# A change to a kernel

A Trainium2 kernel in Tile. Each change is traced through the code before it is run; then its result is given, and at the end why.

## The inputs

From the reference program:

~~~python
D_MODEL = 1024
BATCH = 1
SEQ = 512
DEPTH = 1
CTX_LEN = 256
GRID_W = 64
EPS = 1e-6
MIX_WIDTH = D_MODEL
GLA_WIDTH = MIX_WIDTH // 2
DIFF_WIDTH = MIX_WIDTH - GLA_WIDTH
GLA_HEADS = 4
GLA_DV = GLA_WIDTH // GLA_HEADS
GLA_DK = GLA_DV // 2
GLA_QK = GLA_HEADS * GLA_DK
GLA_GATE_RANK = 16
GLA_GATE_NORM = 16.0
GLA_CHUNK = 64
DIFF_HEADS = 4
DIFF_DV = DIFF_WIDTH // DIFF_HEADS
DIFF_DH = DIFF_DV // 2
ROPE_BASE = 10000.0
ROPE_AXIS_DIM = DIFF_DH // 2
Q_BLOCK = 128
FFN_HIDDEN = ((8 * D_MODEL // 3 + 255) // 256) * 256
IN_SIZES = (GLA_QK, GLA_QK, GLA_WIDTH, GLA_WIDTH, 2 * GLA_GATE_RANK, DIFF_WIDTH, DIFF_WIDTH, DIFF_WIDTH)
W_IN_COLS = sum(IN_SIZES)
CHUNK = 64
D_FF = 2816
A_HEADS = 8
A_HEAD_DIM = 64
A_Q_W = A_HEADS * A_HEAD_DIM
IDX_HEADS = 8
IDX_DIM = 64
TOPK_MAX = 256
B_HEADS = 8
QK_NOPE = 64
QK_ROPE = 32
V_DIM = 64
Q_LORA = 384
KV_LORA = 256
B_V_W = B_HEADS * V_DIM
ROPE_THETA = 10000.0
NUM_BUCKETS = 32
MAX_DISTANCE = 128
IN_COLS = sum(IN_SIZES_2)
def setup_inputs(seed=0):
    out = dict(first_inputs(seed))
    for name, value in second_inputs(seed + 1).items():
        if name != "x":
            out[name + "_2"] = value
    return out
def setup_inputs(seed=0):
    import zlib
    import numpy as np
    out = dict(_drawn_inputs(seed))
    spreads = {}
    factors = {'b_mod': 3.929,
     'norm1_g': 8.0,
     'gla_gate_bias': 8.0,
     'gla_norm_g': 8.0,
     'diff_q_norm_g': 8.0,
     'diff_k_norm_g': 8.0,
     'diff_lambda_q': 8.0,
     'diff_lambda_k': 8.0,
     'diff_norm_g': 36.022,
     'norm2_g': 8.0,
     'b_ada_2': 4.072,
     'g_ffn1_2': 8.0,
     'g_mix_2': 7.828,
     'g_cq_2': 8.0,
     'w_uq_2': 3.414,
     'g_ckv_2': 8.0,
     'w_uk_2': 3.861,
     'rel_bias_2': 20.722,
     'g_ffn2_2': 7.447}
    for name, (base, spread) in spreads.items():
        noise = np.random.default_rng([zlib.crc32(name.encode()), seed]).standard_normal(out[name].shape)
        drawn = base * np.exp(spread * noise) if base else spread * noise
        out[name] = __import__('jax').numpy.asarray(drawn.astype(out[name].dtype))
    for name, factor in factors.items():
        out[name] = (out[name] * factor).astype(out[name].dtype)
    return out
~~~

## The kernel

This version passes the check below. Parts that the changes do not touch are left out, as marked.

~~~python
from contextlib import ExitStack
from itertools import islice
import numpy as np
import concourse.bass as bass
import concourse.tile as tile
from concourse import mybir
from concourse._compat import with_exitstack
F32 = mybir.dt.float32
F32R = mybir.dt.float32r
BF16 = mybir.dt.bfloat16
I32 = mybir.dt.int32
U8 = mybir.dt.uint8
AF = mybir.ActivationFunctionType
ALU = mybir.AluOpType
AX = mybir.AxisListType
NT = 512
NCX = 256
KD = 8
EPS = 1e-6
BIG = 1.0e30
TAKEN = -3.0e38
LEVELS = (64, 32, 16, 8, 4, 2, 1)
GROUPS = ((0, 8), (8, 7), (15, 7))
NHID = 22
NA, NE, ND = 14, 4, 20
PG, PB, PC = 2, 4, 2
def _bucket_steps():
    n_at = list(range(0, 8)) + [8, 12, 16, 23, 32, 46, 64, 91]
    order, steps = [15], [-float(1 << 30)]
    for b in range(14, -1, -1):
        order.append(b)
        steps.append(-(n_at[b + 1] - 1.0))
    for b in range(1, 16):
        order.append(16 + b)
        steps.append(float(n_at[b]))
    return order, steps
# ... lines 37 to 45 left out
    row, col = (t // 64).astype(np.float32), (t % 64).astype(np.float32)
# ... lines 47 to 74 left out
_CONST_A = ("ident", "perm", "dmask", "freq", "steps", "q4mask")
def _feat(v):
    v = np.asarray(v)
    v = v.reshape(v.shape[:-1] + (v.shape[-1] // 128, 128))
    return np.moveaxis(v, -1, 0)
def _rows(w, kt):
    w = np.asarray(w)
    m = w.shape[1] // 128
    return np.ascontiguousarray(w.reshape(kt, 128, m, 128).transpose(2, 1, 0, 3)).reshape(m, 128, kt * 128)
def _modw(w):
    w = np.asarray(w)
    n = w.shape[1] // 1024
    return np.ascontiguousarray(w.reshape(8, 128, n, 8, 4, 32).transpose(2, 0, 1, 4, 3, 5)).reshape(n, 8, 128, 1024)
_SMALLS = (
# ... lines 89 to 92 left out
def pack(inp):
# ... lines 94 to 111 left out
    order, _ = _bucket_steps()
# ... lines 113 to 118 left out
    sm["rb"] = np.tile(rb, (4, 1))
    sm["rb_prev"] = np.tile(rp, (4, 1))
# ... lines 121 to 136 left out
    def tokw(v, per):
        kt, n = v.shape[0] // 128, v.shape[1]
        return np.ascontiguousarray(v.reshape(kt // per, per, 128, n).transpose(0, 2, 1, 3)).reshape(kt // per, 128, per * n)
# ... lines 140 to 147 left out
    def ffn(a, b, name):
        t = _rows(a, 8)
        out[name + "_in"] = np.ascontiguousarray(t.reshape(2, NHID, 128, 1024).transpose(1, 2, 0, 3)).reshape(NHID, 128, 2048)
        for i, (k0, n) in enumerate(GROUPS):
            out[f"{name}_out{i}"] = _rows(b[k0 * 128:(k0 + n) * 128], n)
# ... lines 153 to 170 left out
def kernel_body(ctx: ExitStack, tc: tile.TileContext, A: dict, out: bass.AP, dbg=None):
    nc = tc.nc
    V, SC, PE, GP = nc.vector, nc.scalar, nc.tensor, nc.gpsimd
    const = ctx.enter_context(tc.tile_pool(name="const", bufs=1))
    sp = ctx.enter_context(tc.tile_pool(name="s", bufs=1))
    sq_p = ctx.enter_context(tc.tile_pool(name="sq", bufs=5))
    wr = ctx.enter_context(tc.tile_pool(name="wr", bufs=3))
    wh = ctx.enter_context(tc.tile_pool(name="wh", bufs=4))
    wl = ctx.enter_context(tc.tile_pool(name="wl", bufs=4))
    dram = ctx.enter_context(tc.tile_pool(name="dram", bufs=1, space=bass.MemoryType.DRAM))
    tiny = ctx.enter_context(tc.tile_pool(name="tiny", bufs=12))
    ps_p = ctx.enter_context(tc.tile_pool(name="ps", bufs=1, space=bass.MemoryType.PSUM))
    def S(name, dt=F32):
        return sp.tile([128, 1024], dt, tag="a", name=name, bufs=NA)
    def E(name, dt=F32):
        return sp.tile([128, 1024], dt, tag="e", name=name, bufs=NE)
    def D(name, dt=F32):
        return sp.tile([128, 1024], dt, tag="d", name=name, bufs=ND)
    def SQ(name):
        return sq_p.tile([128, 256], F32, tag="sq", name=name)
    def T(name, n=4, dt=F32):
        t = tiny.tile([128, 16], dt, tag="t", name=name)
        return t[:, :n]
    def M(name, n=8):
        t = tiny.tile([128, 16], F32, tag="m", name=name, bufs=8)
        return t[:, :n]
    def G(name="g"):
        return ps_p.tile([128, 512], F32, tag="g", name=name, bufs=PG)
    def B(name="a"):
        return ps_p.tile([128, 512], F32, tag="b", name=name, bufs=PB)
    def C(name="c"):
        return ps_p.tile([128, 512], F32, tag="c", name=name, bufs=PC)
    def see(name, ap):
        if dbg is not None and name in dbg:
            nc.sync.dma_start(out=dbg[name], in_=ap)
    c3 = const.tile([128, 24], F32, name="c3")
    nc.scalar.dma_start(out=c3, in_=A["c3"])
    widths = {"ident": 128, "perm": 128, "dmask": 32, "freq": 16, "steps": 1, "q4mask": 32}
    ca = const.tile([128, sum(widths.values())], F32, name="ca")
# ... lines 210 to 215 left out
    smalls = const.tile([128, sum(w for _, w in _SMALLS)], F32, name="smalls")
# ... lines 217 to 222 left out
    def x_tiles(src, queue):
        xs[:] = [D(f"x{i}") for i in range(4)]
        for i in range(4):
            queue.dma_start(out=xs[i], in_=src[:, 2 * i:2 * i + 2, :])
    def xk(k):
        return xs[k // 2][:, (k % 2) * 512:(k % 2) * 512 + 512]
# ... lines 229 to 232 left out
    ones = const.tile([128, 128], F32, name="ones")
    V.memset(ones, 1.0)
    csil = const.tile([128, 24], F32, name="csil")
    SC.activation(csil, c3, AF.Silu)
    modx = const.tile([128, 48], F32, name="modx")
    modc = const.tile([128, 16], F32, name="modc")
    mod2 = const.tile([128, 72], F32, name="mod2")
    def mod_raw(src):
        raw = wr.tile([128, 1024], F32, tag="raw", name="raw")
        nc.sync.dma_start(out=raw, in_=src)
        return raw
    def mod_close(ps, dst, bias):
        t = SQ("modt")
        q8 = lambda a: a.rearrange("p (q r) -> p q r", r=32)
        V.tensor_tensor(q8(t), q8(ps), cs["dmask"].unsqueeze(1).to_broadcast([128, 8, 32]), op=ALU.mult)
        r = T("modr", 8)
        V.tensor_reduce(r, q8(t), axis=AX.X, op=ALU.add)
        V.tensor_tensor(dst, r, bias, op=ALU.add)
    def mod_mm(p, lhsT, src, first, last):
        for g in range(4):
            PE.matmul(p[32 * g:32 * g + 32, :256], lhsT=lhsT, rhs=src[:, 256 * g:256 * g + 256],
                      start=first, stop=last, tile_position=(0, 32 * g))
    def mod_vec(src, ci, dst, bias, pool=False):
        acc = D("macc")
        for k in range(KD):
# ... lines 258 to 271 left out
    def load_w(src, n):
        raw = wr.tile([128, 1024], F32, tag="raw", name="raw")
        nc.sync.dma_start(out=raw[:, :n], in_=src)
        hi = wh.tile([128, 1024], F32R, tag="hi", name="hi")
        lo = wl.tile([128, 1024], F32R, tag="lo", name="lo")
        SC.copy(hi[:, :n], raw[:, :n])
        V.tensor_tensor(lo[:, :n], raw[:, :n], hi[:, :n].bitcast(F32), op=ALU.subtract)
        return hi, lo
    def mm3(ps, whi, wlo, xh, xl, first, last):
        PE.matmul(ps, lhsT=whi, rhs=xh, start=first, stop=False)
        PE.matmul(ps, lhsT=whi, rhs=xl, start=False, stop=False)
        PE.matmul(ps, lhsT=wlo, rhs=xh, start=False, stop=last)
    def mul(w, kt, ps, f, mc=128):
        hi, lo = w
        for k in range(kt):
            c = slice(k * mc, k * mc + mc)
            xh, xl = f(k)
            mm3(ps, hi[:, c], lo[:, c], xh, xl, k == 0, k == kt - 1)
    def half(f, hf):
        return lambda k: tuple(a[:, hf * 256:hf * 256 + 256] for a in f(k))
    def proj(src, kt, jobs):
        w = load_w(src, kt * 128)
        for ps, f in jobs:
            mul(w, kt, ps, f)
    def proj_halves(srcs, kt, outs, f):
        ws = [load_w(s, kt * 128) for s in srcs]
        for hf in range(2):
            for k in range(kt):
                c = slice(k * 128, k * 128 + 128)
                xh, xl = half(f, hf)(k)
                for (hi, lo), ps in zip(ws, outs):
                    mm3(ps[:, hf * 256:hf * 256 + 256], hi[:, c], lo[:, c], xh, xl, k == 0, k == kt - 1)
    def proj_tok(src, kt, per, n, toks):
        us = [load_w(src[u], per * n) for u in range(kt // per)]
        for f, evac in toks:
            ps = G("ptok")
            for k in range(kt):
                xh, xl = f(k)
                hi, lo = us[k // per]
                c = slice((k % per) * n, (k % per) * n + n)
                PE.matmul(ps[:, :n], lhsT=xh, rhs=hi[:, c], start=k == 0, stop=False)
                PE.matmul(ps[:, :n], lhsT=xh, rhs=lo[:, c], start=False, stop=False)
                PE.matmul(ps[:, :n], lhsT=xl, rhs=hi[:, c], start=False, stop=k == kt - 1)
            evac(ps[:, :n])
            yield
    def emit(*gens):
        for g in gens:
            for _ in g:
                pass
    def chain(*gens):
        for g in gens:
            yield from g
    def step(g, n):
        for _ in islice(g, n):
            pass
# ... lines 327 to 340 left out
    def split(dst_hi, dst_lo, src):
        SC.copy(dst_hi, src)
        V.tensor_tensor(dst_lo, src, dst_hi.bitcast(F32), op=ALU.subtract)
    def rsq(v, n):
        y, t = T("rsy", n), T("rst", n)
        V.tensor_scalar(y.bitcast(I32), v.bitcast(I32), -0.5, 1597463007.0, op0=ALU.mult, op1=ALU.add)
        for _ in range(3):
            V.scalar_tensor_tensor(t, y, -0.5, y, op0=ALU.mult, op1=ALU.mult)
            V.tensor_tensor(t, t, v, op=ALU.mult)
            V.scalar_tensor_tensor(y, t, 1.5, y, op0=ALU.add, op1=ALU.mult)
        return y
    def norm_factor(src, name):
        acc = SQ("nacc")
        for k in range(KD):
            if k == 0:
                SC.activation(acc, src(k), AF.Square)
            else:
                sq = SQ("nsq")
                SC.activation(sq, src(k), AF.Square)
                V.tensor_tensor(acc, acc, sq, op=ALU.add)
        ps = B("nps")
        for t in range(2):
            PE.matmul(ps[:, t:t + 1], lhsT=acc[:, t * 128:t * 128 + 128], rhs=ones[:, 0:1], start=True, stop=True)
        v = T("nv", 2)
        V.tensor_scalar(v, ps[:, 0:2], 1.0 / 1024, EPS, op0=ALU.mult, op1=ALU.add)
        y = rsq(v, 2)
        dg = SQ("ndg")
        V.tensor_tensor(dg.rearrange("p (t i) -> p t i", t=2), ident.unsqueeze(1).to_broadcast([128, 2, 128]),
                        y.unsqueeze(2).to_broadcast([128, 2, 128]), op=ALU.mult)
        pr = B("nbc")
        PE.matmul(pr[:, :256], lhsT=ones, rhs=dg, start=True, stop=True)
        return pr[:, :256]
    def modulated(ks, src, r, gs, sh, dst):
        for k in ks:
            t = SQ("mt")
            V.scalar_tensor_tensor(t, src(k), gs[:, k:k + 1], r, op0=ALU.mult, op1=ALU.mult)
            hi, lo = dst(k)
            SC.activation(hi, t, AF.Identity, bias=sh[:, k:k + 1])
            V.scalar_tensor_tensor(lo, t, sh[:, k:k + 1], hi.bitcast(F32), op0=ALU.add, op1=ALU.subtract)
    def gains(g, scale, name):
        t = const.tile([128, 8], F32, name=name)
        V.scalar_tensor_tensor(t, scale, 1.0, g, op0=ALU.add, op1=ALU.mult)
        return t
    def pair(t):
        return t[:, 0:512], t[:, 512:1024]
    def xh_(hf):
        return lambda k: xk(k)[:, hf * 256:hf * 256 + 256]
    def norm_x(g, scale, sh, name):
        h, gs = [], []
        def go(hf):
            if not h:
                gs.append(gains(g, scale, name))
                h.extend(D(f"h{k}", F32R) for k in range(KD))
            r = norm_factor(xh_(hf), f"r{hf}")
            modulated(range(KD), xh_(hf), r, gs[0], sh, half(lambda k: pair(h[k]), hf))
        return (lambda k: pair(h[k])), go
    def add_out(ps, m, gate, hf=None):
        x = xk(m) if hf is None else xh_(hf)(m)
        V.scalar_tensor_tensor(x, ps, gate[:, m:m + 1], x, op0=ALU.mult, op1=ALU.add)
    def out_gemm(srcs, kt, f2, gate, after, halves=False):
        if not halves:
            for m in range(KD):
                if m < 4 or after is None:
                    ps = G("dn")
                    proj(srcs[m], kt, [(ps, f2(None))])
                    add_out(ps, m, gate)
        else:
            for m in range(4):
                w = load_w(srcs[m], kt * 128)
                ps = G("dn")
                for hf in range(2):
                    mul(w, kt, ps[:, hf * 256:hf * 256 + 256], f2(hf))
                add_out(ps, m, gate)
        if after is not None:
            ms = range(4, KD)
            ws = [load_w(srcs[m], kt * 128) for m in ms]
            for hf in range(2):
                for m, w in zip(ms, ws):
                    ps = B("dn")
                    mul(w, kt, ps[:, :256], f2(hf))
                    add_out(ps[:, :256], m, gate, hf)
                after(hf)
    def by_half(f):
        return lambda hf: f if hf is None else half(f, hf)
    background = []
    def bg():
        while background:
            try:
                next(background[0])
                return
            except StopIteration:
                background.pop(0)
    def ffn(name, h, gate, after):
        for gi, (k0, n) in enumerate(GROUPS):
            hid = []
            for i in range(n):
# ... lines 437 to 454 left out
                for _ in range((2 * (i > 2), 3, 2)[gi]):
                    bg()
            out_gemm(A[f"{name}_out{gi}"], n, by_half(lambda k: pair(hid[k])), gate, after if gi == 2 else None)
    gs_c = const.tile([128, 8], F32, name="gs_c")
    gs_1 = const.tile([128, 8], F32, name="gs_1")
    hx = [D(f"hx{k}", F32R) for k in range(KD)]
    hcp = [D(f"hc{k}", F32R) for k in range(4)]
    hx_k = lambda k: pair(hx[k])
    def hc_k(k):
        b = (k % 2) * 512
        return hcp[k // 2][:, b:b + 256], hcp[k // 2][:, b + 256:b + 512]
    ctx_k = lambda k: cT[k // 4][:, (k % 4) * 256:(k % 4) * 256 + 256]
    facs = [norm_factor(ctx_k, "rc")] + [norm_factor(xh_(hf), "rx") for hf in range(2)]
    fsb = []
    for i, f in enumerate(facs):
        t = SQ(f"fac{i}")
        V.tensor_copy(t, f)
        fsb.append(t)
    for hq in range(2):
        pv = [G("modp") for _ in range(2)]
        for k in range(KD):
            raw = mod_raw(A["w_mod0"][hq, k])
            for v in range(2):
                PE.matmul(pv[v][0:2], lhsT=csil[:, k:16:8], rhs=raw[:, v * 512:v * 512 + 512], start=k == 0, stop=k == KD - 1)
        row = S("mrow")
        for v in range(2):
            (SC.copy if v else V.tensor_copy)(row[0:2, v * 512:v * 512 + 512], pv[v][0:2])
        pt = B("mrT")
        for i in range(8):
# ... lines 484 to 493 left out
        for hf in range(2):
# ... lines 495 to 497 left out
    c4 = lambda t: t.rearrange("p (c i) -> p c i", i=128)
# ... lines 499 to 508 left out
    nbias = const.tile([128, 4], F32, name="nbias")
# ... lines 510 to 520 left out
        V.tensor_scalar(t, u, 30.0, None, op0=ALU.min)
# ... lines 522 to 524 left out
        SC.activation(t, t, AF.Ln, bias=1.0)
    for t, u in zip(ga, gu):
        V.tensor_tensor(u, u, t, op=ALU.max)
    cf, eb, cec = S("cf"), S("eb"), S("cec")
    tb = const.tile([128, 8], F32, name="tb")
# ... lines 530 to 537 left out
    V.tensor_tensor(eb, eb, gu[1], op=ALU.subtract)
# ... lines 539 to 543 left out
        ps, pc = G(), G()
# ... lines 545 to 548 left out
        ps = G()
        proj(A["w_fm"][2 + m], KD, [(ps, hx_k)])
        SC.activation(gq[:, m * 512:m * 512 + 512], ps, AF.Copy, scale=0.125)
    def tok_k(t):
        if t < 2:
            return lambda k: tuple(a[:, t * 128:t * 128 + 128] for a in hc_k(k))
        return lambda k: tuple(a[:, (t - 2) * 128:(t - 2) * 128 + 128] for a in hx_k(k))
    def tok_store(dst):
        def put(t):
            return lambda ps: SC.copy(dst[t // 2][:, (t % 2) * 512:(t % 2) * 512 + 512], ps)
        return [(tok_k(t), put(t)) for t in range(6)]
# ... lines 560 to 563 left out
    dec = const.tile([128, 16], F32, name="dec")
    SC.activation(dec[:, 0:8], c4(cf)[:, :, 127], AF.Exp, scale=-1.0 / 16)
    SC.activation(dec[:, 8:16], tb, AF.Exp, scale=-1.0 / 16)
    st = []
    def state(srcs, prev, a, dst):
        kk = S("ktok")
        ps = B("kT")
        i = 0
        for k_ap, _ in srcs:
# ... lines 573 to 576 left out
        ps = B("st")
# ... lines 578 to 592 left out
        orders = ([0, 1, 2, 3], [3, 2, 1, 0])
# ... lines 594 to 608 left out
        V.tensor_tensor(c4(kx[0]), cl_b, c4(cf), op=ALU.subtract)
        SC.activation(kx[0], kx[0], AF.Exp, scale=-1.0 / 16)
        SC.activation(kx[1], eb, AF.Exp, scale=-1.0 / 16)
# ... lines 612 to 621 left out
    lev = const.tile([128, 896], U8, name="lev")
# ... lines 623 to 625 left out
    at = [S(f"at{i}") for i in range(2)]
    def block(e, cp, i):
        j, p = divmod(i, 2)
        ch = 2 * cp + j
        return slice(64 * e, 64 * e + 64), slice(p * 512 + ch * 128, p * 512 + ch * 128 + 128), (p, ch)
# ... lines 631 to 662 left out
    def levels():
        for li, h in enumerate(LEVELS + (0,)):
            level(li, h)
            yield
# ... lines 667 to 669 left out
        SC.activation(qf, cf, AF.Exp, scale=-1.0 / 16)
        V.tensor_tensor(qf, qf, gq, op=ALU.mult)
        V.tensor_tensor(c4(qb), tb_b, c4(eb), op=ALU.subtract)
        SC.activation(qb, qb, AF.Exp, scale=-1.0 / 16)
        V.tensor_tensor(qb, qb, gq, op=ALU.mult)
# ... lines 675 to 694 left out
    dng = const.tile([128, 2], F32, name="dng")
# ... lines 696 to 701 left out
    lam = const.tile([128, 4], F32, name="lam")
# ... lines 703 to 713 left out
    g8 = lambda t: t.rearrange("p (g f) -> p g f", f=64)
    def normed(ps, which, t, scale2, dst_=None):
        n = E("dn_")
        SC.activation(n[:, 512:1024], ps, AF.Square)
        v = T("dv", 8)
        V.tensor_reduce(v, g8(n[:, 512:1024]), axis=AX.X, op=ALU.add)
        V.tensor_scalar(v, v, 1.0 / 64, EPS, op0=ALU.mult, op1=ALU.add)
        y = rsq(v, 8)
        if scale2 != 1.0:
            V.tensor_scalar(y, y, scale2, None, op0=ALU.mult)
        a = n[:, 0:512]
        if t >= 2:
            cosb = rope[:, which * 512 + (t - 2) * 64:which * 512 + (t - 2) * 64 + 64]
            sinb = rope[:, which * 512 + 256 + (t - 2) * 64:which * 512 + 256 + (t - 2) * 64 + 64]
            V.tensor_tensor(g8(a), g8(ps), cosb.unsqueeze(1).to_broadcast([128, 8, 64]), op=ALU.mult)
            for x in range(2):
                dst = n[:, 512:1024].rearrange("p (g x u f) -> p g x u f", x=2, u=2, f=16)
                sv = sinb.rearrange("p (x u f) -> p x u f", x=2, u=2)
                pv = ps.rearrange("p (g x u f) -> p g x u f", x=2, u=2, f=16)
                for u in range(2):
                    V.tensor_tensor(dst[:, :, x, u, :], pv[:, :, x, 1 - u, :],
                                    sv[:, x, u, :].unsqueeze(1).to_broadcast([128, 8, 16]), op=ALU.mult)
            V.tensor_tensor(a, a, n[:, 512:1024], op=ALU.add)
        else:
            V.tensor_tensor(g8(a), g8(ps), gqk[:, 128:192].unsqueeze(1).to_broadcast([128, 8, 64]), op=ALU.mult)
        a2 = a if dst_ is None else dst_
        V.tensor_tensor(g8(a2), g8(a), y.unsqueeze(2).to_broadcast([128, 8, 64]), op=ALU.mult)
        return a2
    def flip(a):
        pt = B("dnT")
        for hd in range(4):
            PE.transpose(pt[:, hd * 128:hd * 128 + 128], a[:, hd * 128:hd * 128 + 128], ident)
        return pt
    rows = lambda c: (slice(64 * c, 64 * c + 64), slice(64 - 64 * c, 128 - 64 * c))
    K2 = [{}, {}]
    def put_k(t):
        def go(ps):
            pt = flip(normed(ps, 1, t, 1.0))
            i = 2 if t < 2 else (t - 2) // 2
            for c in range(2):
                a, b = rows(c)
                if t % 2 == 0:
                    K2[c][i] = D(f"k2{c}{i}", F32R)
                d = K2[c][i].rearrange("p (h k) -> p h k", h=4)[:, :, (t % 2) * 128:(t % 2) * 128 + 128]
                SC.copy(d[a], c4(pt[a]))
                V.tensor_tensor(d[b], c4(pt[a]), d[a].bitcast(F32), op=ALU.subtract)
        return go
    qn_t = lambda qt: qn[qt // 2][:, (qt % 2) * 512:(qt % 2) * 512 + 512]
    def put_q(t):
        def go(ps):
            if t % 2 == 0:
                qn.append(D("qn"))
            normed(ps, 0, t, 0.125, qn_t(t - 2))
        return go
    def stack_q(qt):
        pt = flip(qn_t(qt))
        Q = [S(f"q2{c}", F32R) for c in range(2)]
        for c in range(2):
            a, b = rows(c)
            SC.copy(Q[c][a, 0:512], pt[a])
            SC.copy(Q[c][b, 0:512], pt[a])
            V.tensor_tensor(Q[c][a, 512:1024], pt[a], Q[c][a, 0:512].bitcast(F32), op=ALU.subtract)
            V.tensor_tensor(Q[c][b, 512:1024], pt[a], Q[c][a, 0:512].bitcast(F32), op=ALU.subtract)
        return Q
    dv = [D(f"dv{i}") for i in range(3)]
    dvt = lambda t: dv[t // 2][:, (t % 2) * 512:(t % 2) * 512 + 512]
    qn = []
    gr = []
    def gr_proj():
        gr.extend(S(f"gr{i}") for i in range(2))
        for m in range(4):
            ps = G()
            proj(A["w_fm"][4 + m], KD, [(ps, hx_k)])
            SC.copy(gr[m // 2][:, (m % 2) * 512:(m % 2) * 512 + 512], ps)
            yield
    def mod_1(v, pool=False):
        return mod_vec(A["w_mod"][v], 0, modx[:, 16 + 8 * v:24 + 8 * v], sm["b_mod"][:, 16 + 8 * v:24 + 8 * v], pool)
    mods = chain(*(mod_1(v, True) for v in range(3)))
    fill = chain(proj_tok(A["w_gv"], KD, 2, 512, tok_store(gv)), proj_tok(A["w_dv"], KD, 2, 512, tok_store(dv)))
    for _ in levels():
# ... lines 794 to 797 left out
    for _ in states():
# ... lines 799 to 802 left out
    for _ in outputs():
# ... lines 804 to 806 left out
    def tile_of(ts, q, x):
        if x not in ts[q // 2]:
            ts[q // 2][x] = D("mx", F32R)
        return ts[q // 2][x].rearrange("p (h i) -> p h i", h=4)[:, :, (q % 2) * 128:(q % 2) * 128 + 128]
    Qs, po_, fac_ = {}, {}, {}
    def unit(qt, hd):
        if hd == 0:
            if qt == 0:
                Qs[0] = stack_q(0)
            fac_[qt] = tiny.tile([128, 16], F32, tag="f", name="dfac", bufs=2)
        if hd == 2 and qt < 3:
            Qs[qt + 1] = stack_q(qt + 1)
        Q2, fac = Qs[qt], fac_[qt]
        sx, sc = [B("sx0"), B("sx1")], C("sc")
        for c in range(2):
            for i in range(3):
                d = sx[c][:, i * 256:i * 256 + 256] if i < 2 else sc[:, c * 256:c * 256 + 256]
                for x in range(2):
                    PE.matmul(d, lhsT=Q2[c][:, x * 512 + hd * 128:x * 512 + hd * 128 + 128],
                              rhs=K2[c][i][:, hd * 256:hd * 256 + 256], start=x == 0, stop=x == 1)
        yield
        mx, su = M("mx"), M("su")
        for c in range(2):
            V.tensor_reduce(mx[:, c:c + 1], sx[c], axis=AX.X, op=ALU.max, negate=True)
        V.tensor_reduce(mx[:, 2:4], sc.rearrange("p (c k) -> p c k", c=2), axis=AX.X, op=ALU.max, negate=True)
        V.tensor_tensor(mx[:, 4:6], mx[:, 0:2], mx[:, 2:4], op=ALU.min)
        es = [E("e0"), E("e1")]
        for c in range(2):
            SC.activation(es[c][:, 0:512], sx[c], AF.Exp, bias=mx[:, 4 + c:5 + c], accum_out=su[:, c:c + 1])
            SC.activation(es[c][:, 512:768], sc[:, c * 256:c * 256 + 256], AF.Exp, bias=mx[:, 4 + c:5 + c], accum_out=su[:, 2 + c:3 + c])
        V.tensor_tensor(su[:, 4:6], su[:, 0:2], su[:, 2:4], op=ALU.add)
        V.reciprocal(su[:, 6:8], su[:, 4:6])
# ... lines 839 to 855 left out
        if hd == 0:
            po_[qt] = S("od")
        od = po_[qt]
        SC.copy(od[:, hd * 128:hd * 128 + 128], p1[:, 256:384])
        if hd < 3:
            return
        SC.activation(od[:, 512:1024], od[:, 0:512], AF.Square)
        v = T("dss", 4)
        V.tensor_reduce(v, c4(od[:, 512:1024]), axis=AX.X, op=ALU.add)
        V.tensor_tensor(fac[:, 4:8], fac[:, 0:4], fac[:, 0:4], op=ALU.mult)
        V.tensor_tensor(v, v, fac[:, 4:8], op=ALU.mult)
        V.tensor_scalar(v, v, 1.0 / 128, EPS, op0=ALU.mult, op1=ALU.add)
        y = rsq(v, 4)
        V.tensor_tensor(y, y, fac[:, 0:4], op=ALU.mult)
        V.tensor_tensor(c4(od[:, 0:512]), c4(od[:, 0:512]), y.unsqueeze(2).to_broadcast([128, 4, 128]), op=ALU.mult)
        yield
        yield
        yield
        pt = G("doT")
        for hd in range(4):
            PE.transpose(pt[:, hd * 128:hd * 128 + 128], od[:, hd * 128:hd * 128 + 128], ident)
        SC.activation(tile_of(dmx, qt, 0), c4(pt), AF.Copy, scale=dng[:, 0:1])
        V.scalar_tensor_tensor(tile_of(dmx, qt, 1), c4(pt), dng[:, 0:1], tile_of(dmx, qt, 0).bitcast(F32), op0=ALU.mult, op1=ALU.subtract)
    def merge():
        for t in gr:
            th = S("grt")
            SC.activation(th, t, AF.Tanh, scale=0.5)
            V.scalar_tensor_tensor(t, th, 1.0, t, op0=ALU.add, op1=ALU.mult)
        yield
# ... lines 885 to 897 left out
    def mk(hf):
        def f(k):
            ts = gmx if k < 4 else dmx
            return tuple(ts[hf][x][:, (k % 4) * 256:(k % 4) * 256 + 256] for x in range(2))
        return f
# ... lines 903 to 909 left out
    gt1, gt2, gt3 = (const.tile([128, 8], F32, name=f"hg{i}") for i in range(3))
# ... lines 911 to 915 left out
    spill = dram.tile([128, KD, NT], F32, name="spill")
    for i in range(4):
        nc.scalar.dma_start(out=spill[:, 2 * i:2 * i + 2, :], in_=xs[i])
    def stack(ps, scale, hi_ap, lo_ap):
        SC.activation(hi_ap, ps, AF.Copy, scale=scale)
        V.scalar_tensor_tensor(lo_ap, ps, scale, hi_ap.bitcast(F32), op0=ALU.mult, op1=ALU.subtract)
# ... lines 922 to 930 left out
    ps = G()
# ... lines 932 to 934 left out
    ps = G()
    proj(A["w2"][5], KD, [(ps, h2_k)])
    SC.copy(misc[:, 0:512], ps)
    pt = B("mT")
# ... lines 939 to 942 left out
    wi = const.tile([128, 32], F32, name="wi")
# ... lines 944 to 951 left out
    def select():
        sc2, sc1 = S("score"), S("score")
        score = {1: sc1[:, 0:256], 2: sc1[:, 512:896], 3: sc2[:, 0:512]}
        for qt in range(1, 4):
            nk = 128 * (qt + 1)
            w0 = score[qt]
            for hd in range(8):
                ps = B("ix")
                q_ap = qi[hd // 2][:, (hd % 2) * 384 + (qt - 1) * 128:(hd % 2) * 384 + qt * 128]
                PE.matmul(ps[:, :nk], lhsT=q_ap, rhs=ki[:, 0:nk], start=True, stop=False)
                PE.matmul(ps[:, :nk], lhsT=q_ap, rhs=ki[:, 512:512 + nk], start=False, stop=True)
                t = S("rl")
                SC.activation(t[:, :nk], ps[:, :nk], AF.Relu)
                sw = wi[:, qt * 8 + hd:qt * 8 + hd + 1]
                if hd == 0:
                    V.tensor_scalar(w0, t[:, :nk], sw, None, op0=ALU.mult)
                else:
                    V.scalar_tensor_tensor(w0, t[:, :nk], sw, w0, op0=ALU.mult, op1=ALU.add)
                if hd % 2:
                    yield
            V.memset(w0[0:64, nk - 64:nk], -BIG)
        for qt in range(1, 4):
            nk = 128 * (qt + 1)
            w0 = score[qt]
            for r in range(16):
                m8 = M("m8", 8)
                V.max(m8, w0)
                V.match_replace(w0, m8, w0, TAKEN)
                yield
            V.tensor_scalar(mn(qt)[:, :nk], w0, -2.0e38, -BIG, op0=ALU.is_ge, op1=ALU.mult)
# ... lines 982 to 1005 left out
    hpi = const.tile([128, 1], F32, name="hpi")
    V.memset(hpi, float(np.pi / 2))
    SC.activation(cb, r1, AF.Abs)
    SC.activation(cb, cb, AF.Sin, scale=-1.0, bias=hpi)
# ... lines 1010 to 1019 left out
        pt = B("trT")
# ... lines 1021 to 1024 left out
    see("rot2", rot2)
    def rotate(src, rws, dst):
        ps = B("rt")
        PE.matmul(ps, lhsT=cs["perm"], rhs=src, start=True, stop=True)
        t = S("rtt")
        V.tensor_tensor(t[rws, 0:512], ps[rws], rot2[rws, 512:1024], op=ALU.mult)
        V.tensor_tensor(t[rws, 512:1024], src[rws], rot2[rws, 0:512], op=ALU.mult)
        V.tensor_tensor(dst, t[rws, 0:512], t[rws, 512:1024], op=ALU.add)
    cqn = [[D(f"cq{hf}{x}", F32R) for x in range(2)] for hf in range(2)]
    ckn = [D(f"ck{hf}", F32R) for hf in range(2)]
    def latent(n, g, dst):
        kt = n // 128
        def go(t):
            def put(ps):
                r = S("lat")
                v = T("lss", 1)
                SC.activation(r[:, 512:512 + n], ps, AF.Square, accum_out=v)
                V.tensor_scalar(v, v, 1.0 / n, EPS, op0=ALU.mult, op1=ALU.add)
                y = rsq(v, 1)
                V.scalar_tensor_tensor(r[:, 0:n], ps, y, g, op0=ALU.mult, op1=ALU.mult)
                pt = B("latT")
                for j in range(kt):
                    PE.transpose(pt[:, j * 128:j * 128 + 128], r[:, j * 128:j * 128 + 128], ident)
                hi, lo = (d.rearrange("p (k i) -> p k i", i=256)[:, :, (t % 2) * 128:(t % 2) * 128 + 128] for d in dst(t // 2))
                split(hi, lo, c4(pt[:, :n]))
            return (lambda k: tuple(a[:, t * 128:t * 128 + 128] for a in h2_k(k))), put
        return [go(t) for t in range(4)]
# ... lines 1052 to 1054 left out
    ckv_h = lambda hf: (lambda k: tuple(ckn[hf][:, x * 512 + k * 256:x * 512 + k * 256 + 256] for x in range(2)))
    def lat_proj(src, kt, f2):
        w = load_w(src, kt * 128)
        ps = G("lp")
        for hf in range(2):
            mul(w, kt, ps[:, hf * 256:hf * 256 + 256], f2(hf))
        return ps
    hs = lambda ts, hd: ts[hd // 2][:, (hd % 2) * 512:(hd % 2) * 512 + 512]
    vb, qh, kh = [], [], []
    def latents():
        yield from proj_tok(A["w_ckv"], KD, 4, 256, latent(256, g_lat[:, 384:640], lambda hf: pair(ckn[hf])))
        yield from proj_tok(A["w_cq"], KD, 2, 384, latent(384, g_lat[:, 0:384], lambda hf: [cqn[hf][x][:, 0:768] for x in range(2)]))
        vb.extend(D(f"vb{i}") for i in range(2))
        yield from proj_tok(A["w_uv"], 2, 2, 512, [
            (lambda k, t=t: tuple(a[:, (t % 2) * 128:(t % 2) * 128 + 128] for a in ckv_h(t // 2)(k)),
             lambda ps, t=t: SC.copy(vb[t // 2][:, (t % 2) * 512:(t % 2) * 512 + 512], ps)) for t in range(4)])
        qh.extend(S(f"qh{i}") for i in range(4))
        kh.extend(D(f"kh{i}") for i in range(4))
        kp = S("kp")
        rotate(misc[:, 0:512], slice(64, 96), kp[64:96, 0:512])
        for hd in range(8):
            GP.tensor_copy(hs(kh, hd)[64:96], kp[64:96, 0:512])
        yield
        for m in range(2):
            ps = lat_proj(A["w_uq"][m], 3, cq_h)
            t = S("qpe")
            SC.copy(t[:, 0:512], ps)
            yield
            rotate(t[:, 0:512], slice(0, 128), t[:, 512:1024])
            for i in range(4):
                SC.copy(hs(qh, 4 * m + i)[64:96], t[32 * i:32 * i + 32, 512:1024])
        for m in range(4):
            ps = lat_proj(A["w_uk"][m], 2, ckv_h)
            for e in range(2):
                SC.copy(hs(kh, 2 * m + e)[0:64], ps[64 * e:64 * e + 64])
            ps = lat_proj(A["w_uq"][2 + m], 3, cq_h)
            for e in range(2):
                SC.copy(hs(qh, 2 * m + e)[0:64], ps[64 * e:64 * e + 64])
            yield
    pick = select()
    for i, _ in enumerate(latents()):
        step(pick, 2)
    crow = const.tile([128, 192], BF16, name="crow")
    t = SQ("chunk")
    nc.scalar.dma_start(out=t[:, 0:192], in_=A["const_chunk"])
    V.tensor_copy(crow, t[:, 0:192])
    ob = [D(f"ob{i}", F32R) for i in range(4)]
    ls = 96.0 ** -0.5
    def softmax(ps, scale, e):
        mx = M("mx")
        V.tensor_reduce(mx[:, 0:1], ps, axis=AX.X, op=ALU.max, negate=True)
        if scale != 1.0:
            V.tensor_scalar(mx[:, 0:1], mx[:, 0:1], scale, None, op0=ALU.mult)
        SC.activation(e, ps, AF.Exp, scale=scale, bias=mx[:, 0:1], accum_out=mx[:, 2:3])
        V.reciprocal(mx[:, 3:4], mx[:, 2:3])
        V.tensor_scalar(e, e, mx[:, 3:4], None, op0=ALU.mult)
    bo = {}
    def unit_b(hp, qt):
        nk = 128 * (qt + 1)
        ps = [B("bs") for _ in range(2)]
        for e_ in range(2):
            hd = 2 * hp + e_
            PE.matmul(ps[e_][:, :nk], lhsT=hs(qh, hd)[0:96, qt * 128:qt * 128 + 128], rhs=hs(kh, hd)[0:96, :nk],
                      start=True, stop=False)
            PE.matmul(ps[e_][:, nk - 64:nk], lhsT=crow[:, 0:128], rhs=crow[:, 128:192], start=False, stop=True)
        yield
        es = [E("be") for _ in range(2)]
        for e_ in range(2):
            softmax(ps[e_][:, :nk], ls, es[e_][:, :nk])
        yield
        for e in es:
            pt = C("bT")
            for j in range(qt + 1):
                PE.transpose(pt[:, j * 128:j * 128 + 128], e[:, j * 128:j * 128 + 128], ident)
            SC.copy(e[:, 512:512 + nk], pt[:, :nk])
        yield
        if qt == 0:
            bo[hp] = G("bo")
        po = bo[hp]
        for j in range(qt + 1):
            for e_ in range(2):
                hd = 2 * hp + e_
                PE.matmul(po[64 * e_:64 * e_ + 64, qt * 128:qt * 128 + 128],
                          lhsT=vb[j // 2][:, (j % 2) * 512 + hd * 64:(j % 2) * 512 + hd * 64 + 64],
                          rhs=es[e_][:, 512 + j * 128:640 + j * 128], start=j == 0, stop=j == qt,
                          tile_position=(0, 64 * e_))
        if qt == 3:
            split(ob[hp][:, 0:512], ob[hp][:, 512:1024], po)
# ... lines 1143 to 1157 left out
        ps = G()
# ... lines 1159 to 1171 left out
    first = const.tile([128, 2], F32, name="first")
# ... lines 1173 to 1181 left out
    dl = const.tile([128, 8], F32, name="dl")
    V.tensor_tensor(dl, sm["rb"], sm["rb_prev"], op=ALU.subtract)
    co = const.tile([128, 3, 32], BF16, name="co")
# ... lines 1185 to 1194 left out
    def unit_a(qt, g0):
        nk = 128 * (qt + 1)
        nf = max(nk, 256)
        ps = [B("as") for _ in range(2)]
        for x_ in range(2):
# ... lines 1200 to 1204 left out
            stp = S("stp", F32).bitcast(BF16)
            st = lambda s_: stp[:, s_ * 512:s_ * 512 + nk]
            for s_ in range(4):
                gi = qt * 32 + g * 4 + s_
                V.tensor_scalar(st(s_), pj[:, :nk], thr[:, gi:gi + 1], None, op0=ALU.is_ge)
            for i in range(3):
                for s_ in range(4):
                    PE.matmul(ps[x_][32 * s_:32 * s_ + 32, :nk], lhsT=co[:, i, :], rhs=st(s_), start=False, stop=i == 2,
                              tile_position=(0, 32 * s_))
        yield
        es = [E("ae") for _ in range(2)]
        for x_ in range(2):
            softmax(ps[x_][:, :nk], 1.0, es[x_][:, :nk])
        yield
        for e in es:
            pt = C("aT")
            for j in range(qt + 1):
                PE.transpose(pt[:, j * 128:j * 128 + 128], e[:, j * 128:j * 128 + 128], ident)
            SC.copy(e[:, 512:512 + nk], pt[:, :nk])
        yield
        if g0 == 0:
            ao[qt] = G("ao")
        po = ao[qt]
        for j in range(qt + 1):
            for x_ in range(2):
                PE.matmul(po[64 * x_:64 * x_ + 64, g0 * 128:g0 * 128 + 128], lhsT=mtok(j, 0, 64),
                          rhs=es[x_][:, 512 + j * 128:640 + j * 128], start=j == 0, stop=j == qt,
# ... lines 1232 to 1243 left out
    def gates():
        for m in range(KD):
            sigs[m] = D("sig")
            for z in range(2):
                ps = G("gl")
                proj(A["w2"][11 + 8 * z + m], KD, [(ps, h2_k)])
                SC.activation(sigs[m][:, z * 512:z * 512 + 512], ps, AF.Tanh, scale=0.5)
                yield
    gate = gates()
# ... lines 1253 to 1263 left out
        for hf in range(2):
# ... lines 1265 to 1274 left out
    def final(hf):
        r = norm_factor(xh_(hf), "rf")
        for k in range(KD):
            t = SQ("yo")
            V.scalar_tensor_tensor(t, xh_(hf)(k), sm["g_final"][:, k:k + 1], r, op0=ALU.mult, op1=ALU.mult)
            nc.sync.dma_start(out=out[k][:, hf * 256:hf * 256 + 256], in_=t)
    ffn("f2", h, gt3, final)
def kernel(**inputs):
    import concourse.bacc as bacc
    from concourse.bass_utils import run_bass_kernel_spmd
    arrays = {f"in_{k}_dram": v for k, v in pack(inputs).items()}
    nc = bacc.Bacc("TRN2", target_bir_lowering=False, num_devices=1)
    aps = {k[3:-5]: nc.dram_tensor(k, v.shape, mybir.dt.from_np(v.dtype), kind="ExternalInput").ap() for k, v in arrays.items()}
    out = nc.dram_tensor("out_0_dram", (KD, 128, NT), F32, kind="ExternalOutput").ap()
    with tile.TileContext(nc) as tc:
        kernel_body(tc, aps, out)
    r = run_bass_kernel_spmd(nc, [arrays], core_ids=[0])
    y = r.results[0]["out_0_dram"]
    return np.ascontiguousarray(y.reshape(1, KD * 128, NT).transpose(0, 2, 1))
~~~

## The check

Each version is built for the chip and then run in the instruction-level simulator with its race detector on. The run must end, and the outputs must be finite and agree with the reference within bounds. A version can fail by a data race, a semaphore race, a deadlock, NaN or inf, wrong values, a read of memory that it has not written, or a refusal by the build. The simulator fills memory that was never written with NaN and refuses most reads of bytes that still belong to an earlier tile. Tile gives a tile its slot at its first write; tiles of one tag take their slots in the order in which the code first writes them, while other ready work may be reordered; a deadlock over slots is found when the kernel is built.

## Change 1, to the kernel above

~~~diff
--- before.py
+++ after.py
@@ -358,7 +358,7 @@
                 sq = SQ("nsq")
                 SC.activation(sq, src(k), AF.Square)
                 V.tensor_tensor(acc, acc, sq, op=ALU.add)
-        ps = B("nps")
+        ps = C("nps")
         for t in range(2):
             PE.matmul(ps[:, t:t + 1], lhsT=acc[:, t * 128:t * 128 + 128], rhs=ones[:, 0:1], start=True, stop=True)
         v = T("nv", 2)
@@ -367,7 +367,7 @@
         dg = SQ("ndg")
         V.tensor_tensor(dg.rearrange("p (t i) -> p t i", t=2), ident.unsqueeze(1).to_broadcast([128, 2, 128]),
                         y.unsqueeze(2).to_broadcast([128, 2, 128]), op=ALU.mult)
-        pr = B("nbc")
+        pr = C("nbc")
         PE.matmul(pr[:, :256], lhsT=ones, rhs=dg, start=True, stop=True)
         return pr[:, :256]
     def modulated(ks, src, r, gs, sh, dst):
@@ -405,12 +405,13 @@
                     proj(srcs[m], kt, [(ps, f2(None))])
                     add_out(ps, m, gate)
         else:
+            ws = [load_w(srcs[m], kt * 128) for m in range(4)]
+            pss = [B("dn") for _ in range(4)]
+            for hf in range(2):
+                for m in range(4):
+                    mul(ws[m], kt, pss[m][:, hf * 256:hf * 256 + 256], f2(hf))
             for m in range(4):
-                w = load_w(srcs[m], kt * 128)
-                ps = G("dn")
-                for hf in range(2):
-                    mul(w, kt, ps[:, hf * 256:hf * 256 + 256], f2(hf))
-                add_out(ps, m, gate)
+                add_out(pss[m], m, gate)
         if after is not None:
             ms = range(4, KD)
             ws = [load_w(srcs[m], kt * 128) for m in ms]
@@ -464,11 +465,10 @@
         b = (k % 2) * 512
         return hcp[k // 2][:, b:b + 256], hcp[k // 2][:, b + 256:b + 512]
     ctx_k = lambda k: cT[k // 4][:, (k % 4) * 256:(k % 4) * 256 + 256]
-    facs = [norm_factor(ctx_k, "rc")] + [norm_factor(xh_(hf), "rx") for hf in range(2)]
     fsb = []
-    for i, f in enumerate(facs):
-        t = SQ(f"fac{i}")
-        V.tensor_copy(t, f)
+    for src in (ctx_k, xh_(0), xh_(1)):
+        t = SQ("fac")
+        V.tensor_copy(t, norm_factor(src, "r"))
         fsb.append(t)
     for hq in range(2):
         pv = [G("modp") for _ in range(2)]
@@ -726,18 +726,17 @@
             cosb = rope[:, which * 512 + (t - 2) * 64:which * 512 + (t - 2) * 64 + 64]
             sinb = rope[:, which * 512 + 256 + (t - 2) * 64:which * 512 + 256 + (t - 2) * 64 + 64]
             V.tensor_tensor(g8(a), g8(ps), cosb.unsqueeze(1).to_broadcast([128, 8, 64]), op=ALU.mult)
-            for x in range(2):
-                dst = n[:, 512:1024].rearrange("p (g x u f) -> p g x u f", x=2, u=2, f=16)
-                sv = sinb.rearrange("p (x u f) -> p x u f", x=2, u=2)
-                pv = ps.rearrange("p (g x u f) -> p g x u f", x=2, u=2, f=16)
-                for u in range(2):
-                    V.tensor_tensor(dst[:, :, x, u, :], pv[:, :, x, 1 - u, :],
-                                    sv[:, x, u, :].unsqueeze(1).to_broadcast([128, 8, 16]), op=ALU.mult)
-            V.tensor_tensor(a, a, n[:, 512:1024], op=ALU.add)
+            dst = n[:, 512:1024].rearrange("p (g x u f) -> p g x u f", x=2, u=2, f=16)
+            sv = sinb.rearrange("p (x u f) -> p x u f", x=2, u=2)
+            pv = ps.rearrange("p (g x u f) -> p g x u f", x=2, u=2, f=16)
+            for u in range(2):
+                V.tensor_tensor(dst[:, :, :, u, :], pv[:, :, :, 1 - u, :],
+                                sv[:, :, u, :].unsqueeze(1).to_broadcast([128, 8, 2, 16]), op=ALU.mult)
+            GP.tensor_tensor(a, a, n[:, 512:1024], op=ALU.add)
         else:
             V.tensor_tensor(g8(a), g8(ps), gqk[:, 128:192].unsqueeze(1).to_broadcast([128, 8, 64]), op=ALU.mult)
         a2 = a if dst_ is None else dst_
-        V.tensor_tensor(g8(a2), g8(a), y.unsqueeze(2).to_broadcast([128, 8, 64]), op=ALU.mult)
+        GP.tensor_tensor(g8(a2), g8(a), y.unsqueeze(2).to_broadcast([128, 8, 64]), op=ALU.mult)
         return a2
     def flip(a):
         pt = B("dnT")
@@ -773,7 +772,6 @@
             SC.copy(Q[c][a, 0:512], pt[a])
             SC.copy(Q[c][b, 0:512], pt[a])
             V.tensor_tensor(Q[c][a, 512:1024], pt[a], Q[c][a, 0:512].bitcast(F32), op=ALU.subtract)
-            V.tensor_tensor(Q[c][b, 512:1024], pt[a], Q[c][a, 0:512].bitcast(F32), op=ALU.subtract)
         return Q
     dv = [D(f"dv{i}") for i in range(3)]
     dvt = lambda t: dv[t // 2][:, (t % 2) * 512:(t % 2) * 512 + 512]
@@ -821,9 +819,9 @@
         for c in range(2):
             for i in range(3):
                 d = sx[c][:, i * 256:i * 256 + 256] if i < 2 else sc[:, c * 256:c * 256 + 256]
-                for x in range(2):
-                    PE.matmul(d, lhsT=Q2[c][:, x * 512 + hd * 128:x * 512 + hd * 128 + 128],
-                              rhs=K2[c][i][:, hd * 256:hd * 256 + 256], start=x == 0, stop=x == 1)
+                for x, r in enumerate((slice(0, 128), rows(c)[0])):
+                    PE.matmul(d, lhsT=Q2[c][r, x * 512 + hd * 128:x * 512 + hd * 128 + 128],
+                              rhs=K2[c][i][r, hd * 256:hd * 256 + 256], start=x == 0, stop=x == 1)
         yield
         mx, su = M("mx"), M("su")
         for c in range(2):
@@ -867,7 +865,7 @@
         V.tensor_scalar(v, v, 1.0 / 128, EPS, op0=ALU.mult, op1=ALU.add)
         y = rsq(v, 4)
         V.tensor_tensor(y, y, fac[:, 0:4], op=ALU.mult)
-        V.tensor_tensor(c4(od[:, 0:512]), c4(od[:, 0:512]), y.unsqueeze(2).to_broadcast([128, 4, 128]), op=ALU.mult)
+        GP.tensor_tensor(c4(od[:, 0:512]), c4(od[:, 0:512]), y.unsqueeze(2).to_broadcast([128, 4, 128]), op=ALU.mult)
         yield
         yield
         yield
@@ -1061,6 +1059,7 @@
         return ps
     hs = lambda ts, hd: ts[hd // 2][:, (hd % 2) * 512:(hd % 2) * 512 + 512]
     vb, qh, kh = [], [], []
+    ls = 96.0 ** -0.5
     def latents():
         yield from proj_tok(A["w_ckv"], KD, 4, 256, latent(256, g_lat[:, 384:640], lambda hf: pair(ckn[hf])))
         yield from proj_tok(A["w_cq"], KD, 2, 384, latent(384, g_lat[:, 0:384], lambda hf: [cqn[hf][x][:, 0:768] for x in range(2)]))
@@ -1082,14 +1081,14 @@
             yield
             rotate(t[:, 0:512], slice(0, 128), t[:, 512:1024])
             for i in range(4):
-                SC.copy(hs(qh, 4 * m + i)[64:96], t[32 * i:32 * i + 32, 512:1024])
+                SC.activation(hs(qh, 4 * m + i)[64:96], t[32 * i:32 * i + 32, 512:1024], AF.Copy, scale=ls)
         for m in range(4):
             ps = lat_proj(A["w_uk"][m], 2, ckv_h)
             for e in range(2):
                 SC.copy(hs(kh, 2 * m + e)[0:64], ps[64 * e:64 * e + 64])
             ps = lat_proj(A["w_uq"][2 + m], 3, cq_h)
             for e in range(2):
-                SC.copy(hs(qh, 2 * m + e)[0:64], ps[64 * e:64 * e + 64])
+                SC.activation(hs(qh, 2 * m + e)[0:64], ps[64 * e:64 * e + 64], AF.Copy, scale=ls)
             yield
     pick = select()
     for i, _ in enumerate(latents()):
@@ -1099,15 +1098,12 @@
     nc.scalar.dma_start(out=t[:, 0:192], in_=A["const_chunk"])
     V.tensor_copy(crow, t[:, 0:192])
     ob = [D(f"ob{i}", F32R) for i in range(4)]
-    ls = 96.0 ** -0.5
-    def softmax(ps, scale, e):
+    def softmax(ps, e):
         mx = M("mx")
         V.tensor_reduce(mx[:, 0:1], ps, axis=AX.X, op=ALU.max, negate=True)
-        if scale != 1.0:
-            V.tensor_scalar(mx[:, 0:1], mx[:, 0:1], scale, None, op0=ALU.mult)
-        SC.activation(e, ps, AF.Exp, scale=scale, bias=mx[:, 0:1], accum_out=mx[:, 2:3])
+        SC.activation(e, ps, AF.Exp, bias=mx[:, 0:1], accum_out=mx[:, 2:3])
         V.reciprocal(mx[:, 3:4], mx[:, 2:3])
-        V.tensor_scalar(e, e, mx[:, 3:4], None, op0=ALU.mult)
+        GP.tensor_tensor(e, e, mx[:, 3:4].to_broadcast([128, e.shape[1]]), op=ALU.mult)
     bo = {}
     def unit_b(hp, qt):
         nk = 128 * (qt + 1)
@@ -1120,7 +1116,7 @@
         yield
         es = [E("be") for _ in range(2)]
         for e_ in range(2):
-            softmax(ps[e_][:, :nk], ls, es[e_][:, :nk])
+            softmax(ps[e_][:, :nk], es[e_][:, :nk])
         yield
         for e in es:
             pt = C("bT")
@@ -1214,7 +1210,7 @@
         yield
         es = [E("ae") for _ in range(2)]
         for x_ in range(2):
-            softmax(ps[x_][:, :nk], 1.0, es[x_][:, :nk])
+            softmax(ps[x_][:, :nk], es[x_][:, :nk])
         yield
         for e in es:
             pt = C("aT")
~~~

### Trace

1. The hunks, in order.
- H1, H2: in `norm_factor`, `ps` and `pr` move from tag "b" (4 slots) to tag "c" (2 slots).
- H3: `out_gemm(halves=True)` loads four weights first ("hi", "lo": 4 slots; "raw": 3), takes four "b" tiles, and loops `hf` outside `m`.
- H4: the three start-up factors are each copied to an "sq" tile straight after being made.
- H5: in `normed`, the rotary multiply becomes two 4-D VectorE ops; the add and the final scale move to GpSimd.
- H6: `stack_q` no longer writes `Q[c][b, 512:1024]`.
- H7: in `unit`, the `x == 1` matmul contracts over 64 rows only.
- H8: the `od` scale moves to GpSimd.
- H9, H10: `ls` is defined earlier and folded into the `qh` copies.
- H11 to H13: `softmax` loses `scale`; its last multiply moves to GpSimd.

2. H1, H2, H4: can two "c" slots deadlock? One call writes `nps`, reads it in `V.tensor_scalar(v, ps[:, 0:2], ...)`, then writes `nbc`. Call 1: `nps` takes slot 0, `nbc` slot 1. Call 2: `nps` can take the slot of call 1's `nps`, already read; `nbc` can take that of call 1's `nbc`, whose reader is the copy into `fac`, now traced before call 2. Call 3 repeats this. In `norm_x.go` and `final`, `r` is consumed inside the same call by VectorE ops. PSUM stays at 2 + 4 + 2 = 8 banks. How "c" interleaves with `sc`, `bT` and `aT` depends on `pipeline`, left out.

3. H4: do five "sq" slots suffice? Before, the `fac` tiles came after all three factors. Now call 3 runs with `fac0` and `fac1` held. During its loop the live tiles are `fac0`, `fac1`, `nacc` and `nsq`: 4, with one spare. At `ndg`: `nacc` was last read by the `nps` matmuls, so it is released. `t = SQ("fac")` is created before the call but first written after it, so its slot comes last. Afterwards three `fac` tiles are held with two free, as before the change. No cycle appears.

4. H3: slots and accumulation. Four `hi` and four `lo` fill their pools exactly; each `raw` is released after its copy and subtract, so three rotate. Four "dn" tiles fill "b". The `after` branch then loads four more weights, which wait for the `hf = 1` matmuls, traced earlier; its `B("dn")` tiles wait for `add_out(pss[m], ...)`, also earlier. In bank `pss[m]`, group `hf = 0` (columns 0:256) finishes before `hf = 1` (256:512) starts. The Trainium skill, "PSUM — Partial Sum Buffer", states that a first matmul clears bits over the bank and not data, so the finished half survives. `after(hf)` now draws on "c", which lowers pressure on "b". The call site with `halves=True` is left out.

5. H6, H7: is any unwritten byte of `Q` read? For c = 0, a = 0:64, b = 64:128; for c = 1, a = 64:128, b = 0:64. Columns 0:512 are written on both a and b by the two `SC.copy` lines. Columns 512:1024 are written on a only. The `x = 0` matmul reads rows 0:128 of columns `hd*128` up to 511 at hd = 3. The `x = 1` matmul reads rows `rows(c)[0]` = a of columns 512:640 (hd = 0) to 896:1024 (hd = 3): exactly the written rows. `K2[c][i][a]` holds the high part from `SC.copy(d[a], ...)`. The sum is qhi·khi + qhi·klo + qlo·khi; only lo·lo is dropped, as in `mm3`.

6. H7: is the pair safe on TensorE? Both operands start at partition 0 (c = 0) or 64 (c = 1), so they agree. The Trainium skill, "TensorE: Matmul & The Clock Gate", puts the row position at the operands' start partition and states that matmuls start and end in program order. Run hd = 0, c = 0: i = 0 writes `sx0[0:256]` with a 128-row matmul then a 64-row one; i = 1 does the same in `sx0[256:512]`; i = 2 in `sc[0:256]`. For c = 1: `sx1` twice, then `sc[256:512]`. Bank `sc` therefore receives: full, rows 0:64, (four matmuls to `sx1`), full, rows 64:128. Different row tiles must not write one bank at the same time. The two 64-row writes into `sc` are from different row tiles, but full-array matmuls stand between them, and those occupy all rows, so the two cannot overlap in the array. Whether the builder's tracker treats a full-array write next to a 64-row write as a row-tile conflict, or needs `tile_position` spelled out for base 64, the Trainium skill does not say. This stays the open risk.

7. H5: shapes. `dst[:, :, :, u, :]` is [128, 8, 2, 16] with steps 64, 32, 1; `pv` is the same with `1 - u`; `sv[:, :, u, :]` is [128, 2, 16], broadcast to [128, 8, 2, 16]. Three free dims, one PSUM input. u = 0 and u = 1 together cover all 512 columns of `n[:, 512:1024]`, with the same pairing as the four old ops. They overwrite the squares after `tensor_reduce` has read them, an edge Tile tracks.

8. H5, H8, H11: GpSimd operands. `a`, `n`, `dst_` (`qn`), `od`, `e`, `y` and `mx` all come from SBUF pools with F32 dtype; none is PSUM or F32R. Consecutive Pool ops in `normed` read the partitions that the same core wrote, and Tile adds the wait. The Trainium skill, "GPSIMD Engine Reference", says the shared port with VectorE is contention, which costs time only. `y` ("t", 12 slots) and `mx` ("m", 8 slots) now live until a GpSimd read that depends only on earlier-traced work. `mods` uses `pool=True` in left-out lines, also on GpSimd; Tile orders that queue.

9. H11: the broadcast. `mx[:, 3:4]` is [128, 1], written by `V.reciprocal`; `e.shape[1]` is nk = 128, 256, 384, 512 for qt = 0 to 3. The product is the same as the pointer-scalar form.

10. H9, H10: is the scale applied once? `qh` rows 64:96 and 0:64 both carry `ls`; `kh` does not. Scores become ls·q·k, and `Exp` with bias −max gives the old value up to rounding. The `crow` mask term is no longer scaled by 0.102, so it is about ten times stronger; its constant is in left-out lines. In each row the unmasked keys set the maximum, and masked entries go to exp of a large negative, 0. The partition shift 32·i to 64:96 is unchanged from the copy. `unit_a` had scale 1.0, so nothing changes there. Both printed callers are updated; uses of `ls` later still find the name.

11. Weighing. No certain fault is found. Slot counts close for "c", "sq", "b", "hi" and "lo". The riskiest new access is the 64-row matmul reading `Q2[c][a, 512:1024]` and accumulating into a bank just written by a full-array matmul; the read is closed by `V.tensor_tensor(Q[c][a, 512:1024], ...)`, and the overlap by the full-array matmuls between row tiles. A flagged bank conflict or a slot cycle in left-out pipelining remains possible. The forecast is a pass.

Verdict before the run: it passes the check (chance of passing: 62 in 100).

### Result

The version failed with a data race.

~~~text
PsumBankConflict: PSUM bank conflict (core 0): PE WRITE(sc_2526) and the earlier PE WRITE(sc_2526) both use PSUM bank 0, partitions 0-31, and nothing orders them: the earlier instruction is PE instruction #1148 and engine PE is only synchronized with PE instructions through #1147. PSUM collision: two Tensor Engine matmuls from different row tiles (stationary operands at SBUF partitions 0 and 64, tiling mode 64x128) write the same PSUM bank quadrant (partitions 0-127 and 0-127) without ordering. The PE array runs different row tiles of one tiling mode concurrently; on trn2 this is NRT error 1004 (PSUM_COLLISION) at 4 or more fp32 columns per matmul and silently wrong sums at 1-2 columns.
Prior Instruction I-2532 :  PE Matmult out=[dt.float32@sc_2526_set:[[512, 128], [1, 256]]] in=[dt.float32r@k202_1595_set:[[1024, 64], [1, 256]], dt.float32r@q20_2515_set+512:[[1024, 64], [1, 128]]] start_tensor_calc=False stop_tensor_calc=True tile_size=(64, 128) tile_position=(0, 0) 
Current Instruction I-2538 :  PE Matmult out=[dt.float32@sc_2526_set+256:[[512, 128], [1, 256]]] in=[dt.float32r@k212_1598_set+65536:[[1024, 64], [1, 256]], dt.float32r@q21_2516_set+66048:[[1024, 64], [1, 128]]] start_tensor_calc=False stop_tensor_calc=True tile_size=(64, 128) tile_position=(64, 0)  update:S[PE_49]++1
~~~

## Trying a fix

The message names two TensorE writes to one tile, sc_2526: prior I-2532 (PE #1148) has operands at partition 0, current I-2538 at 64, both in mode 64x128, and nothing orders them. In `unit`, c = 0, i = 2, x = 1 reads `Q2[0][0:64]` into `sc[:, 0:256]`; c = 1, i = 2, x = 1 reads `Q2[1][64:128]` into `sc[:, 256:512]`. The change's `rows(c)[0]` sets this off. Disjoint columns share the bank, and the full-array matmuls between, on which step 6 relied, are not counted as ordering. A repair must keep both narrow matmuls in one row tile. Putting the high K part and low Q part in rows 0:64 for both c does that, without another "c" slot and without restoring the dropped subtraction.

~~~diff
--- before.py
+++ after.py
@@ -756,5 +756,7 @@
                 d = K2[c][i].rearrange("p (h k) -> p h k", h=4)[:, :, (t % 2) * 128:(t % 2) * 128 + 128]
                 SC.copy(d[a], c4(pt[a]))
-                V.tensor_tensor(d[b], c4(pt[a]), d[a].bitcast(F32), op=ALU.subtract)
+                if c:
+                    SC.copy(d[b], c4(pt[a]))
+                V.tensor_tensor(d[64:128], c4(pt[a]), d[a].bitcast(F32), op=ALU.subtract)
         return go
     qn_t = lambda qt: qn[qt // 2][:, (qt % 2) * 512:(qt % 2) * 512 + 512]
@@ -772,5 +774,5 @@
             SC.copy(Q[c][a, 0:512], pt[a])
             SC.copy(Q[c][b, 0:512], pt[a])
-            V.tensor_tensor(Q[c][a, 512:1024], pt[a], Q[c][a, 0:512].bitcast(F32), op=ALU.subtract)
+            V.tensor_tensor(Q[c][0:64, 512:1024], pt[a], Q[c][a, 0:512].bitcast(F32), op=ALU.subtract)
         return Q
     dv = [D(f"dv{i}") for i in range(3)]
@@ -820,5 +822,5 @@
             for i in range(3):
                 d = sx[c][:, i * 256:i * 256 + 256] if i < 2 else sc[:, c * 256:c * 256 + 256]
-                for x, r in enumerate((slice(0, 128), rows(c)[0])):
+                for x, r in enumerate((slice(0, 128), slice(0, 64))):
                     PE.matmul(d, lhsT=Q2[c][r, x * 512 + hd * 128:x * 512 + hd * 128 + 128],
                               rhs=K2[c][i][r, hd * 256:hd * 256 + 256], start=x == 0, stop=x == 1)
~~~

Every x = 1 matmul now starts at partition 0, so `sc` sees one narrow row tile. For c = 1, K rows 0:64 hold high and 64:128 low; the x = 0 sum is unchanged and x = 1 gives qlo·khi. The K subtraction becomes in place over identical elements, and no slot is added. Left-out readers of `K2`, or a later fault of the GpSimd moves or slot changes hidden by this stop, remain the risk; a pass is favoured. Chance of passing: 77 in 100.

The patched version passed the check.

The run confirms that the patch clears the conflict and that the conflict hid no second fault that the check finds; the patched version was not run on a chip. It cures the fault, at the price of one more `SC.copy` per `put_k` call. "A repair must keep both narrow matmuls in one row tile" is too strong: separate PSUM tiles or a real wait would also do. "The K subtraction becomes in place" holds for c = 1 alone; for c = 0 it still reads rows 0:64 and writes 64:128.

## Why change 1 failed

The rule comes from the Trainium skill, "PSUM — Partial Sum Buffer": different row tiles must not access one bank at the same time, and software has to synchronize them. Before the change every matmul of this loop spanned 128 rows, so no row tiles existed.

The pattern is one the skill measured as error 1004, but whether intervening 128-row matmuls keep this pair apart on a chip is not settled (not run).

The trace in hindsight. Step 6 found the pair and stated the rule, then closed it: "full-array matmuls stand between them, and those occupy all rows, so the two cannot overlap in the array." That was assumed. The start and end in program order that the step cites does not mean that one matmul finishes before a later one starts. The printed code decided the case: `rows(1)[0]` is 64:128, and `sc[:, c * 256:c * 256 + 256]` puts both c in one bank with no wait.

Step 6 also placed the open risk on a full-array write beside a 64-row write, while the message names the two 64-row writes. Step 11 repeated the closure, "the overlap by the full-array matmuls between row tiles", and forecast a pass.

To carry over. When a change cuts matmuls' contractions to partition slices with different starts, list for each PSUM tile the start partitions of all short matmuls that write it. Two different starts in one tiling mode, in one bank and 32-partition quadrant, need a real wait or an explicit drain, separate PSUM tiles or a common start; matmuls issued between them are not a wait.
